# Redistribution of the depthwise convolution taps over TensorE, VectorE and GpSimd

A Trainium2 kernel in raw Bass, reviewed for correctness before it was run.

## The reference

~~~python
import math
import jax
import jax.numpy as jnp
from jax import lax
import numpy as np
D_MODEL = 1024
BATCH = 1
SEQ = 256
DEPTH = 2
DEC_BATCH = 8
DEC_SEQ = 1
PAST_LEN = 256
PAGE_SIZE = 128
N_HEADS = 16
HEAD_DIM = D_MODEL // N_HEADS
MOBA_BLOCK = 256
MOBA_TOPK = 3
QUERY_CHUNK = 64
CONV_WIDTH = 31
D_FF = 2816
N_EXPERTS = 8
MOE_TOPK = 2
D_FF_EXPERT = 3584
EXPERT_GROUP = 128
N_ATTN_LAYERS = (DEPTH + 1) // 2
N_CONV_LAYERS = DEPTH // 2
LN_EPS = 1e-5
DEEPNORM_ALPHA = (2 * DEPTH) ** 0.25
DEEPNORM_BETA = (8 * DEPTH) ** -0.25
kernel_name = 'moba_conformer_moe_decoder_step'
def _layernorm(x, g, b):
    xf = x.astype(jnp.float32)
    mu = jnp.mean(xf, axis=-1, keepdims=True)
    var = jnp.mean(jnp.square(xf - mu), axis=-1, keepdims=True)
    y = (xf - mu) * lax.rsqrt(var + LN_EPS) * g.astype(jnp.float32) + b.astype(jnp.float32)
    return y.astype(x.dtype)
def _adaln(c, w, b):
    m = (jax.nn.silu(c) @ w + b).reshape(c.shape[0], 6, 1, D_MODEL)
    return [m[:, k] for k in range(6)]
def _modulate(x, shift, scale):
    return x * (1 + scale) + shift
def _alibi_slopes():
    return 2.0 ** (-8.0 * jnp.arange(1, N_HEADS + 1, dtype=jnp.float32) / N_HEADS)
def _qkv(h, w_qkv):
    n, t, _ = h.shape
    qkv = (h @ w_qkv).reshape(n, t, 3, N_HEADS, HEAD_DIM)
    return qkv[:, :, 0], qkv[:, :, 1], qkv[:, :, 2]
def _moba_core(q, qpos, k_seq, v_seq):
    nq = q.shape[0]
    seq_len = k_seq.shape[0]
    nb = -(-seq_len // MOBA_BLOCK)
    pad = nb * MOBA_BLOCK - seq_len
    kb = jnp.pad(k_seq, ((0, pad), (0, 0), (0, 0))).reshape(nb, MOBA_BLOCK, N_HEADS, HEAD_DIM).transpose(2, 0, 1, 3)
    vb = jnp.pad(v_seq, ((0, pad), (0, 0), (0, 0))).reshape(nb, MOBA_BLOCK, N_HEADS, HEAD_DIM).transpose(2, 0, 1, 3)
    kmean = jnp.mean(kb, axis=2, dtype=jnp.float32)
    own = qpos // MOBA_BLOCK
    gate = jnp.einsum('qhd,hnd->qhn', q.astype(jnp.float32), kmean)
    fully_past = jnp.arange(nb)[None, None, :] < own[:, None, None]
    gate = jnp.where(fully_past, gate, -jnp.inf)
    kk = min(MOBA_TOPK, nb)
    _, top = lax.top_k(gate, kk)
    sel_ok = jnp.broadcast_to(jnp.arange(kk)[None, None, :] < own[:, None, None], (nq, N_HEADS, kk))
    blocks = jnp.concatenate([top, jnp.broadcast_to(own[:, None, None], (nq, N_HEADS, 1)).astype(top.dtype)], axis=-1)
    blk_ok = jnp.concatenate([sel_ok, jnp.ones((nq, N_HEADS, 1), dtype=bool)], axis=-1)
    hidx = jnp.arange(N_HEADS)[None, :, None]
    kg = kb[hidx, blocks]
    vg = vb[hidx, blocks]
    kpos = blocks[..., None] * MOBA_BLOCK + jnp.arange(MOBA_BLOCK)
    dist = qpos[:, None, None, None] - kpos
    ok = blk_ok[..., None] & (dist >= 0)
    s = jnp.einsum('qhd,qhjkd->qhjk', q, kg, preferred_element_type=jnp.float32) * (HEAD_DIM ** -0.5)
    s = s - _alibi_slopes()[None, :, None, None] * dist.astype(jnp.float32)
    s = jnp.where(ok, s, -jnp.inf)
    p = jax.nn.softmax(s.reshape(nq, N_HEADS, -1), axis=-1).reshape(s.shape)
    return jnp.einsum('qhjk,qhjkd->qhd', p.astype(vg.dtype), vg).astype(q.dtype)
def _moba_prompt(q, k, v):
    b, s = q.shape[:2]
    nc = s // QUERY_CHUNK
    q_items = q.reshape(b * nc, QUERY_CHUNK, N_HEADS, HEAD_DIM)
    pos_items = jnp.tile(jnp.arange(s, dtype=jnp.int32).reshape(nc, QUERY_CHUNK), (b, 1))
    b_items = jnp.repeat(jnp.arange(b, dtype=jnp.int32), nc)
    out = lax.map(lambda it: _moba_core(it[0], it[1], k[it[2]], v[it[2]]), (q_items, pos_items, b_items))
    return out.reshape(b, s, N_HEADS, HEAD_DIM)
def _moba_sample(q, k_new, v_new, cache_k, cache_v, layer, page_table):
    ds = q.shape[1]
    past_len = page_table.shape[1] * PAGE_SIZE
    qpos = past_len + jnp.arange(ds, dtype=jnp.int32)
    def one(it):
        qn, kn, vn, pt = it
        k_seq = jnp.concatenate([cache_k[layer, pt].reshape(past_len, N_HEADS, HEAD_DIM), kn.astype(cache_k.dtype)], axis=0)
        v_seq = jnp.concatenate([cache_v[layer, pt].reshape(past_len, N_HEADS, HEAD_DIM), vn.astype(cache_v.dtype)], axis=0)
        return _moba_core(qn, qpos, k_seq, v_seq)
    return lax.map(one, (q, k_new, v_new, page_table))
def _conv_module(h, hist, w_pw1, b_pw1, w_dw, b_dw, ln_gain, ln_bias, w_pw2, b_pw2):
    a, g = jnp.split(h @ w_pw1 + b_pw1, 2, axis=-1)
    u = a * jax.nn.sigmoid(g)
    up = jnp.concatenate([hist.astype(u.dtype), u], axis=1)
    y = lax.conv_general_dilated(up, w_dw[:, None, :].astype(u.dtype), (1,), 'VALID',
                                 dimension_numbers=('NWC', 'WIO', 'NWC'),
                                 feature_group_count=D_MODEL) + b_dw
    y = jax.nn.silu(_layernorm(y, ln_gain, ln_bias))
    return y @ w_pw2 + b_pw2, up[:, -(CONV_WIDTH - 1):]
def _swiglu(h, w1, w3, w2):
    return (jax.nn.silu(h @ w1) * (h @ w3)) @ w2
def _moe(h, w_router, b_router, w1, w3, w2):
    t, d = h.shape
    logits = (h @ w_router + b_router).astype(jnp.float32)
    top_l, top_e = lax.top_k(logits, MOE_TOPK)
    gates = jax.nn.softmax(top_l, axis=-1)
    n_assign = t * MOE_TOPK
    e_flat = top_e.reshape(-1)
    t_flat = jnp.repeat(jnp.arange(t, dtype=jnp.int32), MOE_TOPK)
    g_flat = gates.reshape(-1)
    order = jnp.argsort(e_flat)
    e_s, t_s, g_s = e_flat[order], t_flat[order], g_flat[order]
    counts = jnp.bincount(e_flat, length=N_EXPERTS)
    starts = jnp.cumsum(counts) - counts
    padded = (counts + EXPERT_GROUP - 1) // EXPERT_GROUP * EXPERT_GROUP
    pad_end = jnp.cumsum(padded)
    pad_start = pad_end - padded
    slot = pad_start[e_s] + jnp.arange(n_assign) - starts[e_s]
    n_grp = -(-n_assign // EXPERT_GROUP) + N_EXPERTS
    buf = jnp.zeros((n_grp * EXPERT_GROUP, d), h.dtype).at[slot].set(h[t_s])
    grp_e = jnp.minimum(jnp.searchsorted(pad_end, jnp.arange(n_grp) * EXPERT_GROUP, side='right'), N_EXPERTS - 1)
    def expert_group(args):
        xg, e = args
        return (jax.nn.silu(xg @ w1[e]) * (xg @ w3[e])) @ w2[e]
    out = lax.map(expert_group, (buf.reshape(n_grp, EXPERT_GROUP, d), grp_e)).reshape(-1, d)
    return jax.ops.segment_sum(out[slot] * g_s[:, None].astype(h.dtype), t_s, num_segments=t)
def setup_inputs(seed: int = 0) -> dict:
    key = jax.random.key(seed)
    ks = jax.random.split(key, 32)
    D = D_MODEL
    n_pages = PAST_LEN // PAGE_SIZE
    n_phys = (DEC_BATCH * n_pages * 5) // 4
    def nrm(k, shape, scale):
        return jax.random.normal(k, shape, jnp.float32) * scale
    page_table = jax.random.permutation(ks[5], n_phys)[: DEC_BATCH * n_pages].reshape(DEC_BATCH, n_pages).astype(jnp.int32)
    return {
        'x_prompt': nrm(ks[0], (BATCH, SEQ, D), 1.0),
        'x_sample': nrm(ks[1], (DEC_BATCH, DEC_SEQ, D), 1.0),
        'cache_k': nrm(ks[2], (N_ATTN_LAYERS, n_phys, PAGE_SIZE, N_HEADS, HEAD_DIM), 1.0),
        'cache_v': nrm(ks[3], (N_ATTN_LAYERS, n_phys, PAGE_SIZE, N_HEADS, HEAD_DIM), 1.0),
        'state_conv': nrm(ks[4], (N_CONV_LAYERS, DEC_BATCH, CONV_WIDTH - 1, D), 0.5),
        'page_table': page_table,
        'c_prompt': nrm(ks[6], (BATCH, D), 1.0),
        'c_sample': nrm(ks[7], (DEC_BATCH, D), 1.0),
        'ada_w': nrm(ks[8], (DEPTH, D, 6 * D), 0.5 * D ** -0.5),
        'ada_b': nrm(ks[9], (DEPTH, 6 * D), 0.02),
        'ln_g': 1.0 + nrm(ks[10], (DEPTH, 2, D), 0.02),
        'ln_b': nrm(ks[11], (DEPTH, 2, D), 0.02),
        'attn_w_qkv': nrm(ks[12], (N_ATTN_LAYERS, D, 3 * D), D ** -0.5),
        'attn_w_o': nrm(ks[13], (N_ATTN_LAYERS, D, D), DEEPNORM_BETA * D ** -0.5),
        'conv_w_pw1': nrm(ks[14], (N_CONV_LAYERS, D, 2 * D), D ** -0.5),
        'conv_b_pw1': nrm(ks[15], (N_CONV_LAYERS, 2 * D), 0.02),
        'conv_w_dw': nrm(ks[16], (N_CONV_LAYERS, CONV_WIDTH, D), CONV_WIDTH ** -0.5),
        'conv_b_dw': nrm(ks[17], (N_CONV_LAYERS, D), 0.02),
        'conv_ln_g': 1.0 + nrm(ks[18], (N_CONV_LAYERS, D), 0.02),
        'conv_ln_b': nrm(ks[19], (N_CONV_LAYERS, D), 0.02),
        'conv_w_pw2': nrm(ks[20], (N_CONV_LAYERS, D, D), DEEPNORM_BETA * D ** -0.5),
        'conv_b_pw2': nrm(ks[21], (N_CONV_LAYERS, D), 0.02),
        'ffn_w1': nrm(ks[22], (N_ATTN_LAYERS, D, D_FF), D ** -0.5),
        'ffn_w3': nrm(ks[23], (N_ATTN_LAYERS, D, D_FF), D ** -0.5),
        'ffn_w2': nrm(ks[24], (N_ATTN_LAYERS, D_FF, D), DEEPNORM_BETA * D_FF ** -0.5),
        'moe_w_router': nrm(ks[25], (N_CONV_LAYERS, D, N_EXPERTS), D ** -0.5),
        'moe_b_router': nrm(ks[26], (N_CONV_LAYERS, N_EXPERTS), 0.01),
        'moe_w1': nrm(ks[27], (N_CONV_LAYERS, N_EXPERTS, D, D_FF_EXPERT), D ** -0.5),
        'moe_w3': nrm(ks[28], (N_CONV_LAYERS, N_EXPERTS, D, D_FF_EXPERT), D ** -0.5),
        'moe_w2': nrm(ks[29], (N_CONV_LAYERS, N_EXPERTS, D_FF_EXPERT, D), DEEPNORM_BETA * D_FF_EXPERT ** -0.5),
    }
def reference(x_prompt, x_sample, cache_k, cache_v, state_conv, page_table, c_prompt, c_sample,
              ada_w, ada_b, ln_g, ln_b, attn_w_qkv, attn_w_o,
              conv_w_pw1, conv_b_pw1, conv_w_dw, conv_b_dw, conv_ln_g, conv_ln_b, conv_w_pw2, conv_b_pw2,
              ffn_w1, ffn_w3, ffn_w2, moe_w_router, moe_b_router, moe_w1, moe_w3, moe_w2):
    b, s, d = x_prompt.shape
    db, ds, _ = x_sample.shape
    yp, ys = x_prompt, x_sample
    kp_l, vp_l, ks_l, vs_l, cp_l, cs_l = [], [], [], [], [], []
    for i in range(DEPTH):
        j = i // 2
        shm_p, scm_p, gm_p, shf_p, scf_p, gf_p = _adaln(c_prompt, ada_w[i], ada_b[i])
        shm_s, scm_s, gm_s, shf_s, scf_s, gf_s = _adaln(c_sample, ada_w[i], ada_b[i])
        hp = _modulate(yp, shm_p, scm_p)
        hs = _modulate(ys, shm_s, scm_s)
        if i % 2 == 0:
            qp, kp, vp = _qkv(hp, attn_w_qkv[j])
            qs, kq, vq = _qkv(hs, attn_w_qkv[j])
            mp = _moba_prompt(qp, kp, vp).reshape(b, s, d) @ attn_w_o[j]
            ms = _moba_sample(qs, kq, vq, cache_k, cache_v, j, page_table).reshape(db, ds, d) @ attn_w_o[j]
            kp_l.append(kp)
            vp_l.append(vp)
            ks_l.append(kq)
            vs_l.append(vq)
        else:
            conv_args = (conv_w_pw1[j], conv_b_pw1[j], conv_w_dw[j], conv_b_dw[j],
                         conv_ln_g[j], conv_ln_b[j], conv_w_pw2[j], conv_b_pw2[j])
            mp, cp = _conv_module(hp, jnp.zeros((b, CONV_WIDTH - 1, d), hp.dtype), *conv_args)
            ms, cs = _conv_module(hs, state_conv[j], *conv_args)
            cp_l.append(cp)
            cs_l.append(cs)
        yp = _layernorm(DEEPNORM_ALPHA * yp + (1 + gm_p) * mp, ln_g[i, 0], ln_b[i, 0])
        ys = _layernorm(DEEPNORM_ALPHA * ys + (1 + gm_s) * ms, ln_g[i, 0], ln_b[i, 0])
        hp = _modulate(yp, shf_p, scf_p)
        hs = _modulate(ys, shf_s, scf_s)
        if i % 2 == 0:
            fp = _swiglu(hp, ffn_w1[j], ffn_w3[j], ffn_w2[j])
            fs = _swiglu(hs, ffn_w1[j], ffn_w3[j], ffn_w2[j])
        else:
            fp = _moe(hp.reshape(b * s, d), moe_w_router[j], moe_b_router[j], moe_w1[j], moe_w3[j], moe_w2[j]).reshape(b, s, d)
            fs = _moe(hs.reshape(db * ds, d), moe_w_router[j], moe_b_router[j], moe_w1[j], moe_w3[j], moe_w2[j]).reshape(db, ds, d)
        yp = _layernorm(DEEPNORM_ALPHA * yp + (1 + gf_p) * fp, ln_g[i, 1], ln_b[i, 1])
        ys = _layernorm(DEEPNORM_ALPHA * ys + (1 + gf_s) * fs, ln_g[i, 1], ln_b[i, 1])
    return (yp, ys, jnp.stack(kp_l), jnp.stack(vp_l), jnp.stack(ks_l), jnp.stack(vs_l), jnp.stack(cp_l), jnp.stack(cs_l))
_drawn_inputs = setup_inputs
def setup_inputs(seed=0):
    import zlib
    import numpy as np
    out = dict(_drawn_inputs(seed))
    spreads = {}
    factors = {'conv_b_pw1': 2.754,
     'conv_b_dw': 2.699,
     'conv_ln_g': 13.896,
     'conv_ln_b': 26.953,
     'conv_b_pw2': 3.435,
     'moe_b_router': 10.621}
    for name, (base, spread) in spreads.items():
        noise = np.random.default_rng([zlib.crc32(name.encode()), seed]).standard_normal(out[name].shape)
        drawn = base * np.exp(spread * noise) if base else spread * noise
        out[name] = jnp.asarray(drawn.astype(out[name].dtype))
    for name, factor in factors.items():
        out[name] = (out[name] * factor).astype(out[name].dtype)
    return out
~~~

## The kernel before

This version passed the check below.

Parts that the change does not touch are left out, as marked.

~~~python
from contextlib import ExitStack
import concourse.bass as bass
from concourse import mybir
F32 = mybir.dt.float32
F32R = mybir.dt.float32r
I32 = mybir.dt.int32
U32 = mybir.dt.uint32
ALU = mybir.AluOpType
ACT = mybir.ActivationFunctionType
AX = mybir.AxisListType
P = 128
D = 1024
KC = D // P
TP = 256
NS = 8
T = TP + NS
TILES = ((0, 128), (128, 128), (256, NS))
H, HD = 16, 64
PAST = 256
PAGES = PAST // P
CW = 31
FF = 2816
FM = FF // P
NE = 8
FE = 3584
SMALL = 64
LIST = NE
PE_TAPS = 13
DIAGS = 12
ALPHA = float(4.0 ** 0.25)
EPS = 1e-5
MASKED = -1e30
RING = 7
SLOTW = 2048
UNITS = 2
UW = SLOTW // UNITS
SPLITS = 4
AHEAD = SPLITS // UNITS
TURN = 2
PARTS = 4
NBANK = 6
PRM_LNG, PRM_LNB, PRM_PW1, PRM_BDW, PRM_CLG, PRM_CLB, PRM_PW2, PRM_DW = 96, 128, 160, 176, 184, 192, 200, 256
CHUNKS = ((0, 2), (2, 2), (4, 2), (6, 1))
NCH = len(CHUNKS)
WBUF = 3
def expert_slots():
    slots = []
    for p in range(NCH + 1):
        if p < NCH:
            slots += [("w1", p, i) for i in range(2 * CHUNKS[p][1])]
            slots += [("w3", p, i) for i in range(2 * CHUNKS[p][1])]
        if p:
            slots += [("w2", p - 1, i) for i in range(2 * CHUNKS[p - 1][1])]
    return slots
EXPERT_SLOTS = expert_slots()
ES = len(EXPERT_SLOTS)
LAST_W1 = [EXPERT_SLOTS.index(("w1", p, 2 * CHUNKS[p][1] - 1)) for p in range(NCH)]
LAST_W3 = [EXPERT_SLOTS.index(("w3", p, 2 * CHUNKS[p][1] - 1)) for p in range(NCH)]
TURN_AT = [n + 2 for n in LAST_W3]
TURN_HALVES = {n + b: (p, b) for p, n in enumerate(TURN_AT[:-1]) for b in range(2)}
Y_AT = (2, 5)
GATE_AT, GATE_ROWS_AT, NEXT_AT = 10, 24, 24
X_SMALL_AT, X_LARGE_AT, X_BIG_AT = (35, 36), (33, 36), (32, 34, 36, 38)
BIG = (208, 176)
WIDE = max(BIG)
SLOT_ROWS = BIG + (P,) + 4 * (SMALL,)
SLOTS = len(SLOT_ROWS)
SEQUENCE = (("small", 0), ("big", 0), ("small", 1), ("big", 1), ("small", 2), ("large", 0), ("small", 3), ("small", 4))
FIXED = len(SEQUENCE)
MAX_LOOPED = 5
SLOT_OF = {("big", b): b for b in range(len(BIG))}
SLOT_OF["large", 0] = len(BIG)
SLOT_OF.update({("small", q): len(BIG) + q for q in range(1, 5)})
GROUPS = FE // 256
BEHIND = 2
def second_rows(b):
    n = BIG[b] - P
    return 2 * n if n <= SMALL else n
def big_slots():
    slots = []
    for j in range(GROUPS + BEHIND):
        if j < GROUPS:
            slots += [("w1", j), ("w3", j)]
        if j >= BEHIND:
            slots.append(("w2", j - BEHIND))
    return slots
BIG_SLOTS = big_slots()
assert len(BIG_SLOTS) == ES
Y_BIG_AT = (1, 3)
BIG_GATE_AT, BIG_NEXT_AT, BIG_SCALE_AT = 10, 13, 16
TAIL = ES - BEHIND - 1
def build(nc, x_prompt, x_sample, cache_k, cache_v, state_conv, page_table, c_prompt, c_sample,
# ... lines 93 to 97 left out
    with ctx:
        def sb(name, shape, dt=F32, at=ctx):
            return at.enter_context(nc.sbuf_tensor(name, shape, dt))
        sems = {}
        def ev(name):
            if name not in sems:
                sems[name] = ctx.enter_context(nc.semaphore(name))
# ... lines 105 to 115 left out
        zT = sb("zT", [P, KC, T])
        prm = sb("prm", [P, 512])
        adaT = sb("adaT", [P, 2, 48, 9])
        ident = sb("ident", [P, P])
# ... lines 120 to 138 left out
        banks = ctx.enter_context(nc.psum_tensor("banks", [P, 8, 512], F32))
# ... lines 140 to 142 left out
        def carve(start):
            at = [start]
            def take(n, parts=P):
                a = at[0]
                at[0] += n
                assert at[0] <= arena_end, at[0]
                return arena[0:parts, a:a + n]
            return take
        arow = [arow_sb[:, i, :] for i in range(2)] + [arena[:, arena_w - (i + 1) * 512:arena_w - i * 512] for i in range(2)]
        arena_end = arena_w - 2 * 512
        A = carve(0)
        qkT = A(2 * KC * T).rearrange("p (c t) -> p c t", t=T)
        v_tok = A(2 * D).rearrange("p (i n) -> p i n", i=2)
        v_s = A(D, NS)
        kx = A(2 * D)
        kx_tok = kx.rearrange("p (i n) -> p i n", i=2)
        kx_s = A(D)
        scT = A(2 * P).rearrange("p (g r) -> p g r", g=2)
        S_p = A(2 * 384).rearrange("p (i n) -> p i n", i=2)
        P_p = A(2 * 384).rearrange("p (i n) -> p i n", i=2)
        pt_flat = A(2 * 384)
        PT_p = pt_flat.rearrange("p (i n) -> p i n", i=2)
        dist_p = A(384)
        dist_s = A(PAST)
        e16 = A(16)
        e8 = A(NS)
        e8T = rstd[0:NS, 0:P]
        slope8 = A(H)
        slope8_c = A(1)
        st_p = A(16)
        ss = A(H, NS)
        t16 = A(H)
        s_self = A(8)
        diag = std[:, P:2 * P]
        PD = std[0:NS, 0:P]
        r_off = 2 * KC * T + 2 * D + D + 2 * D + D + 2 * P + 4 * 384
        rows = arena[:, r_off:r_off + 512].rearrange("p (i n) -> p i n", i=4)
        c_off = 2 * KC * T + 2 * D + D + 2 * D + D + 2 * P
        c_rows = arena[0:9, c_off:c_off + D]
        zflat = zT[:, :, :].rearrange("p c t -> p (c t)")
        q_s = zflat[0:NS, 0:D]
        prod = zflat[:, D:2 * D].rearrange("p (g n) -> p g n", g=2)
        own_pv = zflat[:, 0:D]
        S_s, P_s = zflat[:, D:D + PAST], zflat[:, D + PAST:D + 2 * PAST]
        PT_s = zflat[:, D + 2 * PAST:D + 2 * PAST + PAGES * NS * 32].rearrange("p (g q e r) -> p g q e r", g=PAGES, q=4, e=2)
        sq = arena[:, 0:KC * T].rearrange("p (c t) -> p c t", t=T)
        B = carve(0)
        sg = B(2 * T).rearrange("p (i t) -> p i t", i=2)
        gm = B(2 * T).rearrange("p (i t) -> p i t", i=2)
        C = carve(0)
        st_rows = C(2 * D).rearrange("p (i n) -> p i n", i=2)
        _ = C(KC * T - 2 * D)
        up = C(KC * (CW - 1 + TP)).rearrange("p (c t) -> p c t", c=KC)
        us = C(KC * NS * CW).rearrange("p (c n j) -> p c n j", c=KC, n=NS)
        ydw = C(KC * T).rearrange("p (c t) -> p c t", t=T)
        sgc = C(2 * T).rearrange("p (i t) -> p i t", i=2)
        us_prod = C(NS * CW).rearrange("p (n j) -> p n j", n=NS)
        tmp_c = C(T)
        dw_diag = C(DIAGS * P).rearrange("p (i n) -> p i n", i=DIAGS)
        u_p = C(D, CW - 1)
        u_s = C(D, NS)
        pre.close()
        ffn = ExitStack()
        sb("norm_and_gate_rows", [P, KC * T], at=ffn)
        g_hi_f = sb("g_hi_f", [P, FM, T], F32R, at=ffn)
        g_lo_f = sb("g_lo_f", [P, FM, T], F32R, at=ffn)
        ffn.close()
        moe = ExitStack()
        x_s = sb("x_s", [P, KC, 2, SMALL], F32R, at=moe)
        x_all = sb("x_all", [P, KC * 2 * WIDE], F32R, at=moe)
        x_m = x_all[:, 0:2 * KC * P].rearrange("p (s k n) -> p s k n", s=2, k=KC)
        x_big = [x_all[:, 0:KC * 2 * w].rearrange("p (k n) -> p k n", k=KC) for w in BIG]
        g_buf = sb("g_buf", [P, 2, SLOTW], F32R, at=moe)
        h_rows = sb("h_rows", [P, 2, 1024], at=moe)
        g_cols = roots[:, 0:512]
        sel_s = sb("sel_s", [P, 3, SMALL], F32R, at=moe)
        sel_m = sb("sel_m", [P, 3, WIDE], F32R, at=moe)
        joint = cT_sb[:, 0:SMALL]
        iota_twice = cT_sb[:, SMALL:SMALL + P]
        iota_slot = sb("iota_slot", [P, WIDE], at=moe)
        slot_key = sb("slot_key", [P, NE], at=moe)
        slot_top = sb("slot_top", [P, 8], at=moe)
        slot_oh = sb("slot_oh", [P, SLOTS, NE], at=moe)
        slot_rank = sb("slot_rank", [P, SLOTS, 3], at=moe)
        slot_gate = sb("slot_gate", [P, SLOTS, 3], at=moe)
        slot_id = sb("slot_id", [P, SLOTS], at=moe)
        slot_e = sb("slot_e", [P, SLOTS], I32, at=moe)
        slot_rows = sb("slot_rows", [P, SLOTS], at=moe)
        taken_off = sb("taken_off", [P, NE], at=moe)
        logit = sb("logit", [P, 3, NE], at=moe)
        top = sb("top", [P, 3, 8], at=moe)
        topi = sb("topi", [P, 3, 8], U32, at=moe)
        topf = sb("topf", [P, 3, 2], at=moe)
        dif = sb("dif", [P, 3], at=moe)
        edif = sb("edif", [P, 3], at=moe)
        gts = sb("gts", [P, 3, 2], at=moe)
        oh = sb("oh", [P, 2, 3, NE], at=moe)
        sel = sb("sel", [P, 3, NE], at=moe)
        rank_w = sb("rank_w", [P, 3, NE], at=moe)
        gate_w = sb("gate_w", [P, 3, NE], at=moe)
        rank_c = sb("rank_c", [P, 3], at=moe)
        rank_m = sb("rank_m", [P, 3], at=moe)
        gate_c = sb("gate_c", [P, 3], at=moe)
        cnt = sb("cnt", [P, NE], at=moe)
        listed = sb("listed", [P, NE], at=moe)
        scan = sb("scan", [P, 2, 2 * NE], at=moe)
        place = sb("place", [P, NE], at=moe)
        rows_flat = h_rows[:, :, :].rearrange("p b n -> p (b n)")
        scratch = arow_sb[:, :, :].rearrange("p i n -> p (i n)")
        rank_terms, gate_terms = (scratch[:, i * SLOTS * 3 * NE:(i + 1) * SLOTS * 3 * NE].rearrange("p (r i e) -> p r i e", r=SLOTS, i=3) for i in range(2))
        id_terms = scratch[:, 384:384 + SLOTS * NE].rearrange("p (r e) -> p r e", r=SLOTS)
        off_terms = scratch[:, 448:448 + SLOTS * NE].rearrange("p (e r) -> p e r", e=NE)
        at_place, at_value = (scratch[:, 512 + i * 64:512 + i * 64 + LIST * NE].rearrange("p (i e) -> p i e", i=LIST) for i in range(2))
        n_items = sb("n_items", [P, 4], I32, at=moe)
        expert_of = sb("expert_of", [P, LIST], I32, at=moe)
        list_f = sb("list_f", [P, LIST], at=moe)
        h_tok_hi = [h_hi[:, :, :].rearrange("p c t -> p (c t)")[:, i * D:(i + 1) * D] for i in range(2)]
        h_tok_lo = [h_lo[:, :, :].rearrange("p c t -> p (c t)")[:, i * D:(i + 1) * D] for i in range(2)]
        h_tok_hi.append(sb("h_tok_hi2", [P, D], F32R, at=moe)[:, :])
        h_tok_lo.append(sb("h_tok_lo2", [P, D], F32R, at=moe)[:, :])
        hflat = hT[:, :, :].rearrange("p c t -> p (c t)")
        out_sb = hflat[:, 0:D]
        gsel_t = hflat[:, D:D + 384].rearrange("p (i n) -> p i n", i=3)
# ... lines 266 to 290 left out
        KV = [4 + i // 2 + 4 * (i % 2) for i in range(KC)]
# ... lines 292 to 299 left out
        PAGES_AT = ((0, 1), (2, 3), (4,), (5,), (6,), (7,), (), ())
# ... lines 301 to 332 left out
        NPRE = len(stream)
# ... lines 334 to 403 left out
        class Steps:
# ... lines 405 to 412 left out
            def add(self, sem, by):
                self.settle()
                self.eng.sem_inc(sem, by)
                self.n[id(sem)] = self.n.get(id(sem), 0) + by
            def reach(self, behind):
                self.eng.wait_ge(self.sem, self.n[id(self.sem)] - behind)
            def settle(self):
# ... lines 420 to 426 left out
        def _(pe):
# ... lines 428 to 557 left out
            pe.wait_ge(ev("params_loaded"), 16 * 10)
            bk = group("prm")
            for i, r in enumerate((128, 80, 128, 120)):
                mm = pe.transpose(bk[:, i * P:i * P + r], rows[0:r, i, :], ident[0:r, 0:r])
# ... lines 562 to 656 left out
            for e in range(2):
# ... lines 658 to 661 left out
                for half in range(2):
                    for g in range(PAGES):
                        for q in range(4):
                            V = values_of(2 * q + e)
# ... lines 666 to 717 left out
            def taps(c):
                pe.wait_ge(ev("u_chunk_ready"), c // 2 + 1)
                bk = group(("taps", c))
                for i in range(PE_TAPS):
                    pe.wait_ge(ev("diag_ready"), c * PE_TAPS + i + 1)
                    j = CW - PE_TAPS + i
                    mm = pe.matmul(bk[:, 0:TP], dw_diag[:, (c * PE_TAPS + i) % DIAGS, :], up[:, c, j:j + TP],
                                   start=(i == 0), stop=(i == PE_TAPS - 1))
                    if i < PE_TAPS - 1:
                        mm.then_inc(ev("diag_used"), 1)
                filled(mm)
# ... lines 729 to 748 left out
            for c in range(KC - 2):
                mean_chunk(2, ydw, c)
            def turn_u():
                pe.wait_ge(ev("u_ready"), 1)
                turn("u_p", lambda c: up[:, c, TP:TP + CW - 1], CW - 1, 2)
                turn("u_s", lambda c: us[:, c, :, CW - 1], NS, 2)
            norm(2, ydw, sq, beside=beside_norm[2], between=turn_u)
            behind = mean_behind(3, zT)
            dense_first(("p2", 0), "p2_x", lambda k: k // 2 + 1, behind)
# ... lines 758 to 1048 left out
        def _(act):
# ... lines 1050 to 1098 left out
            def affine(n, g, b):
                act.wait_ge(ev("z_rooted"), n + 1)
                for c in range(KC):
                    act.activation(xT[:, c, :], zT[:, c, :], ACT.Identity, bias=prm[:, b + c:b + c + 1],
                                   scale=prm[:, g + c:g + c + 1]).then_inc(ev("affine_ready"), 1)
            act.wait_ge(ev("c_loaded"), 32)
            act.activation(c_rows, c_rows, ACT.Silu).then_inc(ev("silu_c_ready"), 1)
# ... lines 1106 to 1183 left out
            def diagonals(n0, n1):
                for n in range(n0, n1):
                    c, i = divmod(n, PE_TAPS)
                    if n >= DIAGS:
                        cc, ii = divmod(n - DIAGS, PE_TAPS)
                        if ii == PE_TAPS - 1:
                            act.wait_ge(psum_filled, where[("taps", cc)] + 1)
                        else:
                            act.wait_ge(ev("diag_used"), cc * (PE_TAPS - 1) + ii + 1)
                    j = CW - PE_TAPS + i
                    act.activation(dw_diag[:, n % DIAGS, :], ident[:, :], ACT.Copy,
                                   scale=prm[:, PRM_DW + j * KC + c:PRM_DW + j * KC + c + 1]).then_inc(ev("diag_ready"), 1)
            for m in range(KC):
                a, g = ("p1", m // 2), ("p1g", m // 2)
# ... lines 1198 to 1200 left out
                act.activation(sgc[:, m % 2, :], bk[:, 0:T], ACT.Sigmoid,
                               bias=prm[:, PRM_PW1 + KC + m:PRM_PW1 + KC + m + 1]).then_inc(ev("sigmoid_ready"), 1)
                if m % 2:
                    split_behind(a)
# ... lines 1205 to 1207 left out
                    if m > 1:
                        diagonals((m - 3) * PE_TAPS + DIAGS, (m - 1) * PE_TAPS)
                    diagonals((m - 1) * PE_TAPS, (m - 1) * PE_TAPS + DIAGS)
            diagonals((KC - 2) * PE_TAPS + DIAGS, KC * PE_TAPS)
            affine(1, PRM_LNG + KC, PRM_LNB + KC)
            norm(2, ydw, sq)
            act.activation(warm[:, 0:1], eps_t[:, 0:1], ACT.Silu)
            def conv_high(p):
                act.wait_ge(ev("conv_silu_ready"), 2 * p + 2)
                act.copy(h_hi[:, 2 * p:2 * p + 2, :], hT[:, 2 * p:2 * p + 2, :]).then_inc(ev("p2_x_hi_ready"), 1)
            for p in range(4):
                act.wait_ge(ev("conv_normed"), p + 1)
                for c in (2 * p, 2 * p + 1):
                    act.activation(hT[:, c, :], ydw[:, c, :], ACT.Silu, scale=prm[:, PRM_CLG + c:PRM_CLG + c + 1],
                                   bias=prm[:, PRM_CLB + c:PRM_CLB + c + 1]).then_inc(ev("conv_silu_ready"), 1)
                if p:
                    conv_high(p - 1)
# ... lines 1225 to 1339 left out
        def _(dve):
# ... lines 1341 to 1356 left out
            def ada_turn():
                layer, j = pending.pop(0)
                bk = take(("adaT", layer, j))
                plus = 1.0 if (4 * j // KC) % 3 else 0.0
                bias = prm[:, layer * 48 + 4 * j:layer * 48 + 4 * j + 4].unsqueeze(2).to_broadcast([P, 4, 9])
                drained(dve.scalar_tensor_tensor(adaT[:, layer, 4 * j:4 * j + 4, :], bk[:, 0:36].rearrange("p (m n) -> p m n", n=9),
                                                 plus, bias, ALU.add, ALU.add))
# ... lines 1364 to 1403 left out
            def fuse(g, b, layer, k):
                scale, shift = (adaT[:, layer, kk * KC:(kk + 1) * KC, :] for kk in (k + 1, k))
                settle()
                for out, v in ((fuse_a, g), (fuse_b, b)):
                    step(dve.tensor_tensor(out[:, :, :], scale, prm[:, v:v + KC].unsqueeze(2).to_broadcast([P, KC, 9]), ALU.mult))
                settle()
                step(dve.tensor_tensor(fuse_b[:, :, :], fuse_b[:, :, :], shift, ALU.add))
# ... lines 1411 to 1483 left out
            def affine(z, g, b):
                for c in range(KC):
                    step(dve.tensor_scalar(xT[:, c, :], z[:, c, :], prm[:, g + c:g + c + 1], prm[:, b + c:b + c + 1],
                                           ALU.mult, ALU.add))
                announce("ln_done")
# ... lines 1489 to 1493 left out
            for k in range(KC):
                bk = take(("xT", k))
                drained(dve.tensor_copy(xT[:, k, :], bk[:, 0:T]))
            bk = take("prm")
            step(dve.tensor_copy(prm[:, 0:208], bk[:, 0:208]))
            drained(dve.tensor_copy(prm[:, 256:504], bk[:, 256:504]))
            settle()
            def first_modulation(half):
# ... lines 1502 to 1556 left out
            def sample_scores(c):
                name = ("K", c)
                wait_slot(dve, name)
                K = ring[:, index[name] % RING, :].rearrange("p (g d) -> p g d", g=PAGES)
# ... lines 1561 to 1690 left out
                    step.add(psum_drained, 4)
                    split_behind(f3)
                    for mm in (m - 1, m):
                        dve.wait_ge(ev("gm_hi_ready"), mm + 1)
                        step(dve.tensor_tensor(g_lo_f[:, mm, :], gm[:, mm % 2, :], g_hi_f[:, mm, :].bitcast(F32), ALU.subtract))
                    announce("g_pairs_ready")
                if m == 1:
                    ada_row_kept(*beside_norm[0][3])
                    while pending:
                        ada_turn()
                if m == 3:
                    z_rooted(zT)
            dve.wait_ge(ev("affine_ready"), KC)
            residual_start()
            fuse(PRM_LNG + KC, PRM_LNB + KC, 1, 0)
            for cb in range(4):
                for kb in range(2):
                    split_behind(("f2", cb, kb))
                for m in range(2):
                    residual_chunk(0, 5, 2 * cb + m, take(("f2", cb, m)), drained)
                if cb < 3:
                    split_behind(("f2", cb, 2))
            norm_stream(1, zT[:, :, :], "conv_x", ("f2", 3, 2), beside_norm[1])
            z_rooted(zT)
            step(dve.memset(up[:, :, 0:CW - 1], 0.0))
            def w_dw(j, c):
                return prm[:, PRM_DW + j * KC + c:PRM_DW + j * KC + c + 1]
            def tap(j, c):
                ins = dve.scalar_tensor_tensor(ydw[:, c, 0:TP], up[:, c, j:j + TP], w_dw(j, c), ydw[:, c, 0:TP], ALU.mult, ALU.add)
                step(ins)
            def join(c0):
                for c in (c0, c0 + 1):
                    bk = take(("taps", c))
                    drained(dve.tensor_tensor(ydw[:, c, 0:TP], ydw[:, c, 0:TP], bk[:, 0:TP], ALU.add))
                settle()
                for c in (c0, c0 + 1):
                    step(dve.tensor_scalar(ydw[:, c, TP:T], t8[:, c, :], prm[:, PRM_BDW + c:PRM_BDW + c + 1], None, ALU.add),
                         ev("ln_chunk_ready"))
            for j in range(4):
                pair = (2 * j, 2 * j + 1)
                ba = [take((("p1", j), m)) for m in range(2)]
                for m in range(2):
                    take((("p1g", j), m))
                    c = 2 * j + m
                    dve.wait_ge(ev("sigmoid_ready"), c + 1)
                    bias = prm[:, PRM_PW1 + c:PRM_PW1 + c + 1]
                    step(dve.scalar_tensor_tensor(up[:, c, CW - 1:CW - 1 + TP], ba[m][:, 0:TP], bias, sgc[:, m, 0:TP], ALU.add, ALU.mult))
                    step(dve.scalar_tensor_tensor(us[:, c, :, CW - 1], ba[m][:, TP:T], bias, sgc[:, m, TP:T], ALU.add, ALU.mult))
                step.add(psum_drained, 4)
                dve.sem_inc(ev("u_chunk_ready"), 1)
                split_behind(("p1", j))
                split_behind(("p1g", j))
                if j == 0:
                    ada_row_kept(*beside_norm[1][3])
                    for k in range(KC):
                        bk = take(("stT", k))
                        drained(dve.tensor_copy(us[:, k, :, 0:CW - 1], bk[:, 0:240].rearrange("p (n j) -> p n j", n=NS)))
                    while pending:
                        ada_turn()
                    settle()
                for c in pair:
                    b_dw = prm[:, PRM_BDW + c:PRM_BDW + c + 1]
                    taps = prm[:, PRM_DW + c:PRM_DW + c + (CW - 1) * KC + 1:KC].unsqueeze(1).to_broadcast([P, NS, CW])
                    step(dve.tensor_tensor(us_prod, us[:, c, :, :], taps, ALU.mult))
                    step(dve.tensor_scalar(ydw[:, c, 0:TP], up[:, c, 0:TP], w_dw(0, c), b_dw, ALU.mult, ALU.add))
                    settle()
                    step(dve.tensor_reduce(t8[:, c, :], us_prod, AX.X, ALU.add))
                    settle()
                for i in range(1, CW - PE_TAPS):
                    for c in pair:
                        step.reach(1)
                        tap(i, c)
                settle()
                if j:
                    join(2 * j - 2)
            join(KC - 2)
            announce("u_ready")
            centre(2, ydw)
            for half in range(2):
                bk = take(("u_p", half))
                drained(dve.tensor_copy(u_p[:, half * 512:(half + 1) * 512], bk[0:CW - 1, :]))
            for half in range(2):
                bk = take(("u_s", half))
                drained(dve.tensor_copy(u_s[:, half * 512:(half + 1) * 512], bk[0:NS, :]))
            announce("u_tok_ready")
            root(2)
            for p in range(4):
                c = slice(2 * p, 2 * p + 2)
                step(dve.tensor_tensor(ydw[:, c, :], ydw[:, c, :], rstd[:, :].unsqueeze(1).to_broadcast([P, 2, T]), ALU.mult), ev("conv_normed"))
            announce("ln_done")
            for p in range(4):
                c = slice(2 * p, 2 * p + 2)
                dve.wait_ge(ev("p2_x_hi_ready"), p + 1)
                step(dve.tensor_tensor(h_lo[:, c, :], hT[:, c, :], h_hi[:, c, :].bitcast(F32), ALU.subtract), ev("p2_x_lo_ready"))
            for f in beside_norm[2][:3]:
                ada_row_kept(*f)
            dve.wait_ge(ev("affine_ready"), 2 * KC)
            residual_start()
            for c in range(KC):
                bk = take((("p2", c // 2), c % 2))
                drained(dve.tensor_scalar(tmp_c, bk[:, 0:T], prm[:, PRM_PW2 + c:PRM_PW2 + c + 1], None, ALU.add))
                settle()
                residual_chunk(1, 2, c, tmp_c, step)
                if c == 1:
                    ada_row_kept(*beside_norm[2][3])
                    while pending:
                        ada_turn()
                    fuse(PRM_LNG + 2 * KC, PRM_LNB + 2 * KC, 1, 3)
                if c % 2:
                    split_behind(("p2", c // 2))
            norm_modulate(3, zT[:, :, :], PRM_LNG + 2 * KC, PRM_LNB + 2 * KC)
            def lower(w, n):
                dve.wait_ge(ev("moe_hi_ready"), ES * w + n + 1)
                hi, lo = w_unit(n)
                dve.tensor_tensor(lo, ring[:, pos_of(n), :], hi.bitcast(F32), ALU.subtract).then_inc(ev("moe_lo_ready"), 1)
            dve.wait_ge(ev("u_stored"), 32)
            step(dve.memset(logit[:, :, :], 0.0))
            step(dve.memset(rank_w[:, :, :], -1.0))
            step(dve.memset(gate_w[:, :, :], 0.0))
            step(dve.memset(scan[:, :, :], 0.0))
            settle()
            bk = take("logits")
            for i, (t0, tn) in enumerate(TILES):
                (drained if i == 2 else step)(dve.tensor_copy(logit[0:tn, i, :], bk[0:tn, 8 * i:8 * i + 8]))
            settle()
            for i in range(3):
                step(dve.max(top[:, i, :], logit[:, i, :]))
            settle()
            for i in range(3):
                step(dve.max_index(topi[:, i, :], top[:, i, :], logit[:, i, :]))
            step(dve.tensor_tensor(dif[:, :], top[:, :, 1], top[:, :, 0], ALU.subtract))
            announce("top_ready")
# ... lines 1823 to 2101 left out
            for half in range(2):
# ... lines 2103 to 2105 left out
                for c in range(4 * half, 4 * half + 4):
                    g, b = PRM_LNG + 3 * KC + c, PRM_LNB + 3 * KC + c
                    step(dve.tensor_scalar(xT[:, c, :], zT[:, c, :], prm[:, g:g + 1], prm[:, b:b + 1], ALU.mult, ALU.add))
                announce("y_ready")
        @block_.sync
# ... lines 2111 to 2221 left out
            for half in range(2):
                cols = slice(half * 512, (half + 1) * 512)
                for i, (t0, tn) in enumerate(TILES):
                    sp.wait_ge(ev("y_tok_ready"), 3 * half + i + 1)
                    dst = y_prompt[0, t0:t0 + tn, cols] if i < 2 else y_sample[:, 0, cols]
                    sp.dma_start(dst, y_rows[i][0:tn, cols]).then_inc(ev("y_stored"), 16)
            sp.wait_ge(ev("y_stored"), 16 * 6)
        @block_.gpsimd
        def _(pool):
            step = Steps(pool, ev("pool_step"))
            def do(ins):
                step(ins)
                step.settle()
            do(pool.memset(ident[:, :], 0.0))
            do(pool.affine_select(out=ident[:, :], in_=ident[:, :], compare_op=ALU.not_equal, fill=1.0,
                                  base=0, pattern=[[-1, P]], channel_multiplier=1))
            pool.sem_inc(ev("ident_ready"), 1)
            do(pool.memset(ones[:, :], 1.0))
            do(pool.memset(mean_w[:, :], 1.0 / D))
            do(pool.memset(before[:, :], 1.0))
            do(pool.affine_select(out=before[:, :], in_=before[:, :], compare_op=ALU.is_gt, fill=0.0,
                                  base=0, pattern=[[1, P]], channel_multiplier=-1))
            do(pool.iota(iota_e[:, :], pattern=[[1, NE]], base=0, channel_multiplier=0, allow_small_or_imprecise_dtypes=True))
            do(pool.iota(iota_place[:, :], pattern=[[1, LIST]], base=0, channel_multiplier=0, allow_small_or_imprecise_dtypes=True))
            do(pool.memset(eps_t[:, :], EPS))
            for q0, kn, at in ((0, P, 0), (P, TP, P)):
                d = dist_p[:, at:at + kn]
                do(pool.iota(d, pattern=[[1, kn]], base=-q0, channel_multiplier=-1, allow_small_or_imprecise_dtypes=True))
                do(pool.affine_select(out=d, in_=d, compare_op=ALU.is_ge, fill=MASKED, base=q0, pattern=[[-1, kn]],
                                      channel_multiplier=1))
            do(pool.iota(dist_s, pattern=[[1, PAST]], base=-PAST, channel_multiplier=0, allow_small_or_imprecise_dtypes=True))
            do(pool.memset(e16, 0.0))
            for n in range(NS):
                do(pool.affine_select(out=e16, in_=e16, compare_op=ALU.not_equal, fill=1.0, base=-H * n,
                                      pattern=[[-1, H]], channel_multiplier=1))
            do(pool.memset(fold, 0.0))
            for n in range(4):
                do(pool.affine_select(out=fold, in_=fold, compare_op=ALU.not_equal, fill=1.0, base=-32 * n,
                                      pattern=[[-1, 9]], channel_multiplier=1))
            for m, pattern, mult in ((e8, [[-H, NS]], 1), (e8T, [[1, P]], -H)):
                do(pool.memset(m, 1.0))
                do(pool.affine_select(out=m, in_=m, compare_op=ALU.is_ge, fill=0.0, base=0, pattern=pattern,
                                      channel_multiplier=mult))
                do(pool.affine_select(out=m, in_=m, compare_op=ALU.is_ge, fill=0.0, base=H - 1,
                                      pattern=[[-pattern[0][0], pattern[0][1]]], channel_multiplier=-mult))
            for h in range(H):
                do(pool.memset(slope8[:, h:h + 1], 8.0 * 2.0 ** (-8.0 * (h + 1) / H)))
            pool.sem_inc(ev("constants_ready"), 1)
            def store(dst, src, name="kv_stored"):
                pool.dma_start(dst, src).then_inc(ev(name), 16)
            pool.wait_ge(ev("v_ready"), 1)
            store(nv_prompt[0, 0].rearrange("(i p) h d -> p i (h d)", p=P), v_tok)
            store(nv_sample[0, :, 0].rearrange("n h d -> n (h d)"), v_s)
            pool.wait_ge(ev("k_ready"), 1)
            store(nk_prompt[0, 0].rearrange("(i p) h d -> p i (h d)", p=P), kx_tok)
            store(nk_sample[0, :, 0].rearrange("n h d -> n (h d)"), kx_s[0:NS, :])
            store(nc_sample[0, :, 0:CW - 2, :], state_conv[0, :, 1:CW - 1, :], "state_stored")
            pool.wait_ge(ev("ln_done"), 2)
            for i in range(2):
                pool.dma_start(st_rows[0:120, i, :], state_conv[0].rearrange("n j d -> (n j) d")[120 * i:120 * (i + 1), :])\
                    .then_inc(ev("state_loaded"), 16)
            pool.wait_ge(ev("u_tok_ready"), 1)
            store(nc_prompt[0, 0], u_p, "u_stored")
            store(nc_sample[0, :, CW - 2, :], u_s, "u_stored")
            pool.wait_ge(ev("ln_done"), 4)
            pool.wait_ge(ev("u_stored"), 32)
            do(pool.memset(h_tok_hi[2].bitcast(F32), 0.0))
            do(pool.memset(h_tok_lo[2].bitcast(F32), 0.0))
            pool.sem_inc(ev("h_tok_zeroed"), 1)
            pool.memset(zT[:, :, :], 0.0).then_inc(ev("moe_y_zeroed"), 1)
            do(pool.memset(joint[:, :], 0.0))
            for n in range(2):
                do(pool.affine_select(out=joint[:, :], in_=joint[:, :], compare_op=ALU.not_equal, fill=1.0, base=-SMALL * n,
                                      pattern=[[-1, SMALL]], channel_multiplier=1))
            do(pool.iota(iota_slot[:, :], pattern=[[1, WIDE]], base=0, channel_multiplier=0, allow_small_or_imprecise_dtypes=True))
            do(pool.iota(iota_twice[:, :], pattern=[[0, 2], [1, SMALL]], base=0, channel_multiplier=0, allow_small_or_imprecise_dtypes=True))
            for r, rows in enumerate(SLOT_ROWS):
                do(pool.memset(slot_rows[:, r:r + 1], float(rows)))
            pool.sem_inc(ev("moe_constants_ready"), 1)
            pool.wait_ge(ev("state_stored"), 16)
            pool.wait_ge(ev("kv_stored"), 64)
_INS = ['x_prompt', 'x_sample', 'cache_k', 'cache_v', 'state_conv', 'page_table', 'c_prompt', 'c_sample',
        'ada_w', 'ada_b', 'ln_g', 'ln_b', 'attn_w_qkv', 'attn_w_o', 'conv_w_pw1', 'conv_b_pw1', 'conv_w_dw',
        'conv_b_dw', 'conv_ln_g', 'conv_ln_b', 'conv_w_pw2', 'conv_b_pw2', 'ffn_w1', 'ffn_w3', 'ffn_w2',
        'moe_w_router', 'moe_b_router', 'moe_w1', 'moe_w3', 'moe_w2']
_OUTS = [((1, TP, D), 'float32'), ((NS, 1, D), 'float32'),
         ((1, 1, TP, H, HD), 'float32'), ((1, 1, TP, H, HD), 'float32'),
         ((1, NS, 1, H, HD), 'float32'), ((1, NS, 1, H, HD), 'float32'),
         ((1, 1, CW - 1, D), 'float32'), ((1, NS, CW - 1, D), 'float32')]
def kernel(**inputs):
    import numpy as _np
    import concourse.bacc as _bacc
    from concourse import mybir as _mybir
    from concourse.bass_utils import run_bass_kernel_spmd as _run
    nc = _bacc.Bacc("TRN2", target_bir_lowering=False, num_devices=1, dynamic_dma_scratch_size=4096)
    arrays, args = {}, []
    for name in _INS:
        a = _np.ascontiguousarray(inputs[name])
        arrays[f"in_{name}_dram"] = a
        args.append(nc.dram_tensor(f"in_{name}_dram", a.shape, _mybir.dt.from_np(a.dtype), kind="ExternalInput").ap())
    for i, (shape, dtype) in enumerate(_OUTS):
        dt = _mybir.dt.from_np(_np.dtype(dtype))
        args.append(nc.dram_tensor(f"out_{i}_dram", shape, dt, kind="ExternalOutput").ap())
    build(nc, *args)
    r = _run(nc, [arrays], core_ids=[0])
    return tuple(r.results[0][f"out_{i}_dram"] for i in range(len(_OUTS)))
~~~

## The change

The 31-tap depthwise convolution over the prompt was shared by TensorE (13 diagonal matmuls per chunk) and VectorE (18 taps). This version gives taps 0–2 and the bias to the otherwise idle GpSimd, leaves taps 3–18 to VectorE and taps 19–30 to TensorE, and shrinks the diagonal ring to 11. GpSimd starts each pair of channel chunks when `u_chunk_ready` says its input is written. It forms products in a two-slot scratch, adds them into `ydw`, and hands each chunk to VectorE through the `pool_taps` semaphore.

~~~diff
--- before.py
+++ after.py
@@ -24,10 +24,11 @@
 NE = 8
 FE = 3584
 SMALL = 64
 LIST = NE
-PE_TAPS = 13
-DIAGS = 12
+PE_TAPS = 12
+DIAGS = 11
+POOL_TAPS = 3
 ALPHA = float(4.0 ** 0.25)
 EPS = 1e-5
 MASKED = -1e30
 RING = 7
@@ -200,8 +201,9 @@
         tmp_c = C(T)
         dw_diag = C(DIAGS * P).rearrange("p (i n) -> p i n", i=DIAGS)
         u_p = C(D, CW - 1)
         u_s = C(D, NS)
+        tap_product = C(2 * TP).rearrange("p (i t) -> p i t", i=2)
         pre.close()
         ffn = ExitStack()
         sb("norm_and_gate_rows", [P, KC * T], at=ffn)
         g_hi_f = sb("g_hi_f", [P, FM, T], F32R, at=ffn)
@@ -1748,18 +1750,19 @@
                     while pending:
                         ada_turn()
                     settle()
                 for c in pair:
-                    b_dw = prm[:, PRM_BDW + c:PRM_BDW + c + 1]
                     taps = prm[:, PRM_DW + c:PRM_DW + c + (CW - 1) * KC + 1:KC].unsqueeze(1).to_broadcast([P, NS, CW])
                     step(dve.tensor_tensor(us_prod, us[:, c, :, :], taps, ALU.mult))
-                    step(dve.tensor_scalar(ydw[:, c, 0:TP], up[:, c, 0:TP], w_dw(0, c), b_dw, ALU.mult, ALU.add))
                     settle()
                     step(dve.tensor_reduce(t8[:, c, :], us_prod, AX.X, ALU.add))
                     settle()
-                for i in range(1, CW - PE_TAPS):
-                    for c in pair:
-                        step.reach(1)
+                for i in range(POOL_TAPS, CW - PE_TAPS):
+                    for m, c in enumerate(pair):
+                        if i == POOL_TAPS:
+                            dve.wait_ge(ev("pool_taps"), 2 * POOL_TAPS * j + 2 * POOL_TAPS - 1 + m)
+                        else:
+                            step.reach(1)
                         tap(i, c)
                 settle()
                 if j:
                     join(2 * j - 2)
@@ -2279,8 +2282,24 @@
             pool.wait_ge(ev("ln_done"), 2)
             for i in range(2):
                 pool.dma_start(st_rows[0:120, i, :], state_conv[0].rearrange("n j d -> (n j) d")[120 * i:120 * (i + 1), :])\
                     .then_inc(ev("state_loaded"), 16)
+            for j in range(4):
+                pool.wait_ge(ev("u_chunk_ready"), j + 1)
+                for i in range(POOL_TAPS):
+                    for c in (2 * j, 2 * j + 1):
+                        w = prm[:, PRM_DW + i * KC + c:PRM_DW + i * KC + c + 1]
+                        if i:
+                            pool.tensor_scalar(tap_product[:, c % 2, :], up[:, c, i:i + TP], w, None, ALU.mult).then_inc(ev("pool_products"), 1)
+                        else:
+                            pool.tensor_scalar(ydw[:, c, 0:TP], up[:, c, 0:TP], w, prm[:, PRM_BDW + c:PRM_BDW + c + 1], ALU.mult, ALU.add)\
+                                .then_inc(ev("pool_taps"), 1)
+                    for c in (2 * j, 2 * j + 1):
+                        if i:
+                            pool.wait_ge(ev("pool_products"), (POOL_TAPS - 1) * 2 * j + 2 * i - 1 + c % 2)
+                            pool.wait_ge(ev("pool_taps"), POOL_TAPS * 2 * j + 2 * i - 1 + c % 2)
+                            pool.tensor_tensor(ydw[:, c, 0:TP], ydw[:, c, 0:TP], tap_product[:, c % 2, :], ALU.add)\
+                                .then_inc(ev("pool_taps"), 1)
             pool.wait_ge(ev("u_tok_ready"), 1)
             store(nc_prompt[0, 0], u_p, "u_stored")
             store(nc_sample[0, :, CW - 2, :], u_s, "u_stored")
             pool.wait_ge(ev("ln_done"), 4)
~~~

## The check

The check is the build for the chip, then a run in the instruction-level simulator with its race detector on. The run must end, and the outputs must be finite and agree with the reference within bounds. The ways it can end:

A. it passes
B. a data race: two accesses to the same memory (SBUF, PSUM or DRAM) that nothing orders, a PSUM bank conflict among them
C. a semaphore race: a wait that different increments can meet, or an increment or clear that is not ordered with a wait and can change what the wait sees
D. deadlock or hang: instructions wait on each other for ever, whether the build finds the cycle, the simulator stops, or the run times out
E. NaN or inf turns up in an output or on the way
F. wrong values: finite, but they differ from the reference by more than the check allows
G. a read of memory that was never written or still holds another tile's data, or an access out of bounds
H. the build refuses the kernel: no space, an operand or instruction that the hardware rules do not allow, or a check of the builder such as low-precision accumulation
I. the chip stops the program with an error

## The review, before the run

**Tap coverage.** GpSimd does `i` = 0, 1, 2. VectorE does `range(POOL_TAPS, CW - PE_TAPS)`, which is 3..18. TensorE uses `j = CW - PE_TAPS + i`, which is 19..30. Every tap is applied once. The bias moved into the GpSimd tap 0. The sample path keeps its own 31-wide product, and `join` adds its bias.

**`pool_taps`.** Each pair raises it six times, in the order c0, c1 for taps 0, 1, 2.
- Tap 2 of c0 is number 6j+5 and tap 2 of c1 is 6j+6. VectorE waits for `2 * POOL_TAPS * j + 2 * POOL_TAPS - 1 + m`, which is 6j+5+m. This is exact, ending at 24 of 24.
- GpSimd's own wait before an add is 6j+2i-1+c%2. For i=1 that gives 6j+1 and 6j+2 (tap 0 done). For i=2 it gives 6j+3 and 6j+4 (tap 1 done). Both are exact.
- Only GpSimd increments it. Several increments in flight from one engine already occur in the passing kernel, as `step.reach(1)` shows.

**`pool_products`.** Four per pair. The waits are 4j+1, 4j+2, 4j+3 and 4j+4, which match the products.

**VectorE chain.** At `i == POOL_TAPS` the wait replaces `step.reach(1)`. At the next tap `reach(1)` covers the same chunk's previous tap, since the pair alternates.

**Inputs of the new GpSimd work.** `step.add(psum_drained, 4)` settles VectorE before `dve.sem_inc(ev("u_chunk_ready"), 1)`, so `up`, its zeroed head and `prm` are complete. The `ydw` and scratch bytes lie over `g_hi_f`/`g_lo_f`. TensorE's last reads of those precede the `p1` matmuls that VectorE took before that increment.

**Diagonal ring.** `DIAGS = PE_TAPS - 1` still holds. The ACT ranges are 0–11, 11–24, 24–35, 35–48, 48–59, 59–72, 72–83 and 83–96, so all 96 are built once. The `divmod` waits and `% DIAGS` agree on both sides, and the interlock with TensorE has its old shape.

**Space.** C's total rises from 13120 to 13504 words. A already reaches 13665 under the same `arena_end`, so the assertion holds.

**Later reuse.** The scratch overlaps the late MoE row buffers. GpSimd clears those only after `ln_done` 4 and `u_stored`. By then VectorE has waited for `pool_taps` 24, so the last add is finished.

**Deadlock.** GpSimd issues the state loads before it blocks on `u_chunk_ready`. VectorE raises pair j before it needs GpSimd's pair j, and pair j+1 follows pair j's taps. There is no cycle.

**Operand legality and numerics.** All operands are fp32 in SBUF with per-partition fp32 scalars, and no PSUM is touched. Only the order of summation changes.

**Least trusted place.** `tap_product[:, c % 2, :]` is rewritten by the i=2 product while the i=1 add of that chunk may still be reading it. At that issue GpSimd has waited only for `pool_taps` 6j+2, and the add in question is number 6j+3. Only GpSimd's program order separates this read from the later write.

The Trainium skill's GPSIMD reference says a core starts the next instruction when it has finished its own share of the last. Both instructions touch the same partitions on the same cores, so the bytes are safe. A detector that demands completion before any conflicting access on one engine would still report it. The `settle()` between the reduce and the next `us_prod` write hints that such caution may have been needed.

Across pairs the reuse is ordered: VectorE waits for pair j's adds before it raises `u_chunk_ready` j+2. The read-after-write and write-after-write cases on `tap_product` and `ydw` all have explicit waits.

Chances: A 0.62, B 0.28, C 0.02, D 0.02, E 0.01, F 0.01, G 0.01, H 0.02, I 0.01.

Forecast: A

## The result

The version failed with a data race.

~~~text
RaceCondition: Single-core race (core 0)
WRITE(arena) without proper synchronization with prior op READ(arena) which is Pool instruction #67, but this WRITE is only synchronized with Pool instructions through #66.
Prior Instruction I-20045 :  PL TensorTensor wait:S[pool_taps]>=1 out=[dt.float32@arena_set+6384:[[14700, 128], [1, 256]]] in=[dt.float32@arena_set+6384:[[14700, 128], [1, 256]], dt.float32@arena_set+12992:[[14700, 128], [1, 256]]] op=AluOpType.add  update:S[pool_taps]++1
Current Instruction I-20049 :  PL TensorScalarPtr out=[dt.float32@arena_set+12992:[[14700, 128], [1, 256]]] in=[dt.float32@arena_set+2114:[[14700, 128], [1, 256]], dt.float32@prm_set+272:[[512, 128], [1, 1]]] op0=AluOpType.mult reverse0=False op1=AluOpType.bypass reverse1=False apply_transpose=False is_tensor_scalar_addr=False is_scalar_tensor_tensor=False is_tensor_tensor_scan=False negate_second_output=False  update:S[pool_products]++1
~~~

## The repair

A later version passed the same check. Against the failing version:

~~~diff
--- before.py
+++ after.py
@@ -2283,26 +2283,26 @@
             for i in range(2):
                 pool.dma_start(st_rows[0:120, i, :], state_conv[0].rearrange("n j d -> (n j) d")[120 * i:120 * (i + 1), :])\
                     .then_inc(ev("state_loaded"), 16)
             for j in range(4):
                 pool.wait_ge(ev("u_chunk_ready"), j + 1)
                 for i in range(POOL_TAPS):
                     for c in (2 * j, 2 * j + 1):
                         w = prm[:, PRM_DW + i * KC + c:PRM_DW + i * KC + c + 1]
                         if i:
+                            pool.wait_ge(ev("pool_taps"), POOL_TAPS * 2 * j + 2 * i - 1 + c % 2)
                             pool.tensor_scalar(tap_product[:, c % 2, :], up[:, c, i:i + TP], w, None, ALU.mult).then_inc(ev("pool_products"), 1)
                         else:
                             pool.tensor_scalar(ydw[:, c, 0:TP], up[:, c, 0:TP], w, prm[:, PRM_BDW + c:PRM_BDW + c + 1], ALU.mult, ALU.add)\
                                 .then_inc(ev("pool_taps"), 1)
                     for c in (2 * j, 2 * j + 1):
                         if i:
                             pool.wait_ge(ev("pool_products"), (POOL_TAPS - 1) * 2 * j + 2 * i - 1 + c % 2)
-                            pool.wait_ge(ev("pool_taps"), POOL_TAPS * 2 * j + 2 * i - 1 + c % 2)
                             pool.tensor_tensor(ydw[:, c, 0:TP], ydw[:, c, 0:TP], tap_product[:, c % 2, :], ALU.add)\
                                 .then_inc(ev("pool_taps"), 1)
             pool.wait_ge(ev("u_tok_ready"), 1)
             store(nc_prompt[0, 0], u_p, "u_stored")
             store(nc_sample[0, :, CW - 2, :], u_s, "u_stored")
             pool.wait_ge(ev("ln_done"), 4)
             pool.wait_ge(ev("u_stored"), 32)
             do(pool.memset(h_tok_hi[2].bitcast(F32), 0.0))
             do(pool.memset(h_tok_lo[2].bitcast(F32), 0.0))
~~~

## Which parts matter

Each of these was run through the same check:

- only the part of the repair at lines 2292 to 2292 (from `pool.tensor_scalar(tap_product[:, c % 2, :], up[:, c, i:i + TP], w, No`) of the failing version: passed the check
- only the part of the repair at lines 2299 to 2299 (from `pool.wait_ge(ev("pool_taps"), POOL_TAPS * 2 * j + 2 * i - 1 + c % 2)`) of the failing version: failed with a data race, as before

## Why

The fault lies in the reuse of `tap_product` within one pair of chunks. The scratch has one slot per chunk, chosen by `c % 2`. The products for `i` = 1 and `i` = 2 of a chunk therefore write the same 256 words.

For the first pair (j = 0), GpSimd issues the following in code order:

- Tap 0 of chunks 0 and 1, raising `pool_taps` to 1 and 2.
- The `i` = 1 products of chunks 0 and 1, raising `pool_products` to 1 and 2.
- The add of chunk 0 after waits for `pool_products` 1 and `pool_taps` 1. It is `pool_taps` number 3.
- The add of chunk 1 after waits for `pool_products` 2 and `pool_taps` 2. It is number 4.
- The `i` = 2 product of chunk 0, with no wait in front of it.

That last product overwrites slot 0, which the add numbered 3 reads. The highest values waited for by then are `pool_products` 2 and `pool_taps` 2. Nothing shows that number 3 has completed.

The message names this pair of instructions. Summing the carve puts `up` at 2112, `ydw` at 6384 and `tap_product` at 12992. The prior instruction adds 12992 into 6384 after `wait:S[pool_taps]>=1`, which is j = 0, i = 1, chunk 0. The current one writes 12992 and reads 2114 and `prm` 272. Those are `up` shifted by 2 and `PRM_DW + 2 * KC`, so it is i = 2, chunk 0.

"Only synchronized with Pool instructions through #66" also fits, if the numbers count engine instructions alone. The `pool_products` 2 wait is met by the chunk 1 product, which is the engine instruction just before the add reported as #67.

The arithmetic is the same in every pair. The `i` = 2 products of the two chunks need 6j+3 and 6j+4, and the code has waited only for 6j+2. Reuse from one pair to the next is ordered: VectorE waits for `pool_taps` 6j+6 before it raises `u_chunk_ready` for the next pair.

The effective part of the repair is the wait placed before the product, `pool.wait_ge(ev("pool_taps"), POOL_TAPS * 2 * j + 2 * i - 1 + c % 2)`. At `i` = 2 it gives 6j+3 for the first chunk and 6j+4 for the second. These are the very adds that read the slots about to be overwritten. That part alone passed. It waits on the reader's own completion increment, so it orders the two accesses and does not merely quiet the check.

Removing the later `pool_taps` wait cures nothing: that part alone still failed with a data race. In the full repair the removed wait is redundant. The same value has already been waited for on the same engine before the product of that chunk, and the product precedes the add.

The evidence leaves three points open. The message names one conflict, so the chunk 1 reuse and the later pairs rest on the arithmetic. The run with only the removal does not show which pair of instructions it reported. No chip run is shown.

## On a chip

Probably only the checker objects, though no chip run is shown. The Trainium skill's GPSIMD Engine Reference says each Q7 core serves its own 16 partitions and starts the next instruction once it has finished its share of the last. Here the add and the later product use the same partitions, so in each partition a slot's read and overwrite fall to the same core; that this protects the bytes is an inference from that page.

## The review in hindsight

The review found the exact place and the exact numbers: "At that issue GpSimd has waited only for `pool_taps` 6j+2, and the add in question is number 6j+3." It named the cause and still chose A, leaving B at 0.28.

The step that went wrong was the weighing: "so the bytes are safe". Whether a core could corrupt the bytes was not the question, since the check runs a race detector. The review named a detector that would object, left open whether this one does, and bet that it accepts program order on one engine.

The code pointed the other way. On VectorE, `us_prod` is read by `tensor_reduce`, then `settle()` runs, then the next chunk overwrites `us_prod`. That is the same write-after-read on one engine, and it is guarded. On GpSimd, `do` settles after each instruction passed to it. The new code itself waits for GpSimd's own products and adds before it reads them. Set beside these, a reuse with no wait was the odd one out and deserved the forecast.

The counts of `pool_taps` and `pool_products`, the carve and the diagonal ring were judged correctly, and the passing repair leaves them as they were.

## What to carry to other kernels

When work moves to another engine with a small rotating scratch, list three orderings for each slot: write before read, write before write, and read before the next write. Here the third needed a wait on the reader's completion increment although reader and writer are both on GpSimd, because the race detector did not accept program order between them. Compare the highest semaphore value waited for before the overwrite with the reader's number. If the surrounding code settles before every similar reuse, treat an unguarded one as a failure.
